# A change to a kernel

A Trainium2 kernel in raw Bass. Each change is traced through the code before it is run; then its result is given, and at the end why.

## The inputs

From the reference program:

~~~python
D_MODEL = 1024
BATCH = 1
SEQ = 512
DEPTH = 1
HEAD_DIM = 64
N_HEADS_SB = 8
N_HEADS_FOX = 8
D_SB = N_HEADS_SB * HEAD_DIM
D_FOX = N_HEADS_FOX * HEAD_DIM
D_MIX = D_SB + D_FOX
D_IN = 3 * D_SB + 3 * D_FOX + N_HEADS_FOX
D_FF = 2816
D_PLE = 256
BLOCK_Q = 128
EPS = 1e-6
FFN_RES_WEIGHT = 0.5
FORGET_BIAS_INIT = 3.0
kernel_name = "hybrid_stickbreak_fox_macaron_block"
_drawn_inputs = setup_inputs
def setup_inputs(seed: int = 0) -> dict:
    key = jax.random.key(seed)
    ks = iter(jax.random.split(key, 32))
    def dense(shape, fan_in):
        return jax.random.normal(next(ks), (DEPTH,) + shape, jnp.float32) * (fan_in ** -0.5)
    def gain(dim):
        return 1.0 + 0.02 * jax.random.normal(next(ks), (DEPTH, dim), jnp.float32)
    inp = {}
    inp["x"] = jax.random.normal(next(ks), (BATCH, SEQ, D_MODEL), jnp.float32)
    inp["p"] = jax.random.normal(next(ks), (DEPTH, BATCH, SEQ, D_PLE), jnp.float32)
    inp["ffn1_pre_g"] = gain(D_MODEL)
    inp["ffn1_w_gate"] = dense((D_MODEL, D_FF), D_MODEL)
    inp["ffn1_w_up"] = dense((D_MODEL, D_FF), D_MODEL)
    inp["ffn1_w_down"] = dense((D_FF, D_MODEL), D_FF)
    inp["ffn1_post_g"] = gain(D_MODEL)
    inp["mix_pre_g"] = gain(D_MODEL)
    inp["w_in"] = dense((D_MODEL, D_IN), D_MODEL)
    inp["b_forget"] = FORGET_BIAS_INIT + 0.5 * jax.random.normal(next(ks), (DEPTH, N_HEADS_FOX), jnp.float32)
    inp["sb_group_g"] = gain(D_SB)
    inp["fox_group_g"] = gain(D_FOX)
    inp["w_out"] = dense((D_MIX, D_MODEL), D_MIX)
    inp["mix_post_g"] = gain(D_MODEL)
    inp["ffn2_pre_g"] = gain(D_MODEL)
    inp["ffn2_w_gate"] = dense((D_MODEL, D_FF), D_MODEL)
    inp["ffn2_w_up"] = dense((D_MODEL, D_FF), D_MODEL)
    inp["ffn2_w_down"] = dense((D_FF, D_MODEL), D_FF)
    inp["ffn2_post_g"] = gain(D_MODEL)
    inp["ple_pre_g"] = gain(D_MODEL)
    inp["w_ple_gate"] = dense((D_MODEL, D_MODEL), D_MODEL)
    inp["w_ple_proj"] = dense((D_PLE, D_MODEL), D_PLE)
    inp["ple_post_g"] = gain(D_MODEL)
    return inp
def setup_inputs(seed=0):
    import zlib
    import numpy as np
    out = dict(_drawn_inputs(seed))
    spreads = {}
    factors = {'ffn1_pre_g': 3.938,
     'ffn1_post_g': 5.565,
     'mix_pre_g': 3.333,
     'sb_group_g': 23.919,
     'fox_group_g': 24.442,
     'mix_post_g': 12.32,
     'ffn2_pre_g': 24.019,
     'ffn2_post_g': 37.685,
     'ple_pre_g': 33.9,
     'ple_post_g': 24.111}
    for name, (base, spread) in spreads.items():
        noise = np.random.default_rng([zlib.crc32(name.encode()), seed]).standard_normal(out[name].shape)
        drawn = base * np.exp(spread * noise) if base else spread * noise
        out[name] = __import__('jax').numpy.asarray(drawn.astype(out[name].dtype))
    for name, factor in factors.items():
        out[name] = (out[name] * factor).astype(out[name].dtype)
    return out
~~~

## The kernel

This version passes the check below. Parts that the changes do not touch are left out, as marked.

~~~python
import concourse.bass as bass
from concourse import mybir
from contextlib import ExitStack
P = 128
SEQ = 512
D = 1024
DC = D // P
FF = 2816
FC = FF // P
HEADS = 8
HD = 64
TILES = HEADS // 2
D_PLE = 256
TB = SEQ // P
EPS = 1e-6
MASKED = -1e30
GAINS = [("ffn1_pre_g", 8), ("ffn1_post_g", 8), ("mix_pre_g", 8), ("sb_group_g", 4), ("fox_group_g", 4),
         ("mix_post_g", 8), ("ffn2_pre_g", 8), ("ffn2_post_g", 8), ("ple_pre_g", 8)]
GAIN_AT = {}
GAIN_ROWS = 0
for _name, _rows in GAINS:
    GAIN_AT[_name] = GAIN_ROWS
    GAIN_ROWS += _rows
SLOTS = 4
STEP_UNITS = 8
STEPS = FC // 2
UP_UNITS = STEPS * STEP_UNITS
DOWN_UNITS = 2 * FC
TILE_UNITS = 12
PARTS = DC
PAIR_UNITS = 3
OUT_UNITS = PARTS + PAIR_UNITS * (DC // 2)
EARLY = 6
FIRST_AHEAD = [(), (), (), (), (0,), (1,), (2, 3), (4, 5)]
TAIL_STEPS = 2
BODY_STEPS = STEPS - TAIL_STEPS
TAIL_UNITS = 4 * TAIL_STEPS
PLE_UNITS = 20
U_UP = [0, UP_UNITS + DOWN_UNITS + TILES * TILE_UNITS + OUT_UNITS]
U_DOWN = [u + UP_UNITS for u in U_UP]
U_MIX = U_DOWN[0] + DOWN_UNITS
U_OUT = U_MIX + TILES * TILE_UNITS
U_PAIR = U_OUT + PARTS
UNITS = U_DOWN[1] + DOWN_UNITS
MIX_PAIRS = [(0, 1), (2, 5), (3, 4)]
MIX_FIRST = [(0, 0), (0, 1), (1, 0), (1, 1), (0, 2), (1, 2), (2, 0), (2, 1), (3, 0), (2, 2), (3, 2), (3, 1)]
MIX_BANK = [5, 6, 7, 0, 1, 4]
Z_AT = {0: (0, 0, 512), 1: (1, 0, 384), 3: (1, 384, 128), 2: (2, 0, 256)}
Z_BANKS = [[0], [1, 3], [2]]
Z_W = [512, 512, 256]
Z_COLS = sum(Z_W)
PART_BANKS = [[(4, 7), (4,), (1,)], [(7,), (4, 0), (1,)]]
PART_AT = [[(0, 1), (2,), (3,)], [(4,), (5, 6), (7,)]]
L_AT = {3: (0, 0, 512), 2: (1, 0, 384), 0: (1, 384, 128), 1: (2, 0, 256)}
PROJ_BANK = [5, 6, 7, 4] * 2
GATE_BANK = [4, 5, 6, 7] * 2
XT_BANK = [1, 2, 3, 0] * 2
N_FFN1_PRE, N_FFN1_POST, N_MIX_PRE, N_SB, N_FOX, N_MIX_POST, N_FFN2_PRE, N_FFN2_POST, N_PLE_PRE = range(9)
def build(nc, t, out):
    f32, f32r = mybir.dt.float32, mybir.dt.float32r
    ALU, ACT, AX = mybir.AluOpType, mybir.ActivationFunctionType, mybir.AxisListType.X
    MUL, ADD, SUB, MAX, MIN = ALU.mult, ALU.add, ALU.subtract, ALU.max, ALU.min
    def ds(start, size):
        return bass.ds(start, size)
    with ExitStack() as ctx:
        def sb(name, shape, dt=f32):
            return ctx.enter_context(nc.sbuf_tensor(name, shape, dt))
        def sem(name):
            return ctx.enter_context(nc.semaphore(name))
        def plain(ap):
            return ap.bitcast(f32)
        xT = sb("xT", [P, DC, SEQ])
        xg = sb("xg", [P, 2, DC, SEQ], f32r)
# ... lines 74 to 78 left out
        sq = sb("sq", [P, 2, SEQ])
# ... lines 80 to 88 left out
        stat = sb("stat", [P, 4, TB])
        cols = sb("cols", [P, 4, TB])
        ident_r, tri_r, full_r, mask_sb, mask_fx = (const_r[:, i, :] for i in range(5))
        H = [big[:, 0:FC, :], big[:, FC:2 * FC, :]]
# ... lines 93 to 104 left out
        w_ple = [big[:, 0:PLE_UNITS, :], big[:, FC:FC + PLE_UNITS, :]]
# ... lines 106 to 109 left out
        sig = gu
        g_post = scratch[:, 2048:3072]
        p_in = scratch[:, 5120:6144].rearrange("p (b n) -> p b n", n=D_PLE)
        pT = [scratch[:, 4096 + i * SEQ:4096 + (i + 1) * SEQ] for i in range(2)]
        e_tok = [w_raw[:, i, :] for i in range(TB)] + [scratch[:, 4096 + i * SEQ:4096 + (i + 1) * SEQ] for i in range(TB)]
# ... lines 115 to 125 left out
        bank = [ctx.enter_context(nc.psum_tensor(f"bank{i}", [P, SEQ], f32)) for i in range(8)]
        Z, O_BANK, G_BANK, L_BANKS, T_BANK = bank[0:3], bank[3], bank[4], [bank[5], bank[6]], bank[7]
# ... lines 128 to 147 left out
            "z_done", "absz", "exp_z", "lnz", "sp_full", "sp_hi", "sp_lo", "tri_done", "a_exp", "a_hi", "a_lo"))
        aug_ready, l_done, neg_max, p_exp, rcp, p_scaled, pt_done, pt_hi, pt_lo = map(sem, (
            "aug_ready", "l_done", "neg_max", "p_exp", "rcp", "p_scaled", "pt_done", "pt_hi", "pt_lo"))
        o_done, o_hi, o_out = sem("o_done"), sem("o_hi"), sem("o_out")
        part_hi, part_lo = sem("part_hi"), sem("part_lo")
        fox_done, y_half, y_out = sem("fox_done"), sem("y_half"), sem("y_out")
        p_t, p_copied, p_hi, p_lo = sem("p_t"), sem("p_copied"), sem("p_hi"), sem("p_lo")
        ple_loaded = [sem(f"ple_loaded{i}") for i in range(2)]
        ple_hi, ple_lo, g_post_loaded = sem("ple_hi"), sem("ple_lo"), sem("g_post_loaded")
        e_done, e_copied, gate_done, sig_done, e_out, e_squared, eg_out = map(sem, (
            "e_done", "e_copied", "gate_done", "sig_done", "e_out", "e_squared", "eg_out"))
        pre_ln, pre_ready, post_sum, post_ln, post_ready = map(sem, (
            "pre_ln", "pre_ready", "post_sum", "post_ln", "post_ready"))
        xt_done, out_ready = sem("xt_done"), sem("out_ready")
        out_stored = [sem(f"out_stored{i}") for i in range(4)]
        block = ctx.enter_context(nc.Block())
        @block.sync
        def _(sp):
            def load_gains(names, loaded):
                for name, rows in names:
                    sp.dma_start(gains_in[GAIN_AT[name]:GAIN_AT[name] + rows, :],
                                 t[name][0].rearrange("(c p) -> c p", p=P)).then_inc(loaded, 16)
            load_gains(GAINS[:1], first_gains_loaded)
            x_rows = t["x"][0].rearrange("(b p) d -> p b d", p=P)
            def load_x(half):
                c = slice(512 * half, 512 * half + 512)
                sp.dma_start(x_in[:, :, c], x_rows[:, :, c]).then_inc(x_loaded[half], 16)
            load_x(0)
            w_in = t["w_in"][0].rearrange("(k p) n -> p k n", p=P)
            def load_unit(u, slot, src, k, size=4 * P):
                if not isinstance(u, int) or u >= SLOTS:
                    sp.wait_ge(w_lo, u - SLOTS + 1)
                dst = w_raw[:, slot, 0:size].rearrange("p (k n) -> p k n", k=k)
                sp.dma_start(dst, src).then_inc(raw_loaded[slot], 16)
            def load_up(f):
                w = [t[f"ffn{f + 1}_w_{kind}"][0].rearrange("(k p) n -> p k n", p=P) for kind in ("gate", "up")]
                def step_unit(s, j):
                    q, kind = divmod(j, 2)
                    load_unit(U_UP[f] + STEP_UNITS * s + j, j % SLOTS,
                              w[kind][:, 2 * q:2 * q + 2, ds(s * 256, 256)], 2)
                def step(s):
                    for j in range(STEP_UNITS):
                        step_unit(s, j)
# ... lines 191 to 204 left out
            def load_ple(i, slot, src):
                if not isinstance(i, int) or i >= 2:
                    sp.wait_ge(ple_lo, i - 1)
                sp.dma_start(ple_raw[slot].unsqueeze(1), src).then_inc(ple_loaded[slot], 16)
            def load_gates(step):
                for i in range(2):
                    load_ple(2 * step + i, i, w_pg[:, ds(step - 2, 1), 512 * i:512 * i + 512])
            def load_down(f):
                w = t[f"ffn{f + 1}_w_down"][0].rearrange("(k p) n -> p k n", p=P)
                def step(s):
                    for j in range(4):
                        half, c = divmod(j, 2)
                        load_unit(U_DOWN[f] + 4 * s + j, j,
                                  w[:, ds(2 * s + c, 1), 512 * half:512 * half + 512], 1)
# ... lines 219 to 221 left out
                else:
                    step(0)
                    step(1)
                    sp.wait_ge(h_lo_s, 4 * STEPS)
                    for s in range(1, 3):
                        if s > 1:
# ... lines 228 to 239 left out
            load_up(0)
            sp.dma_start(b_col[:, :], t["b_forget"][0].rearrange("(h o) -> h o", o=1)).then_inc(b_loaded, 16)
            sp.dma_start(wf_raw, w_in[:, :, 6 * 512:6 * 512 + HEADS]).then_inc(wf_loaded, 16)
            load_down(0)
            w_six = w_in[:, :, 0:6 * 512].rearrange("p k (c n) -> p k c n", n=512)
            for j, (kp, cp) in enumerate(MIX_FIRST):
                u = U_MIX + j
                sp.wait_ge(w_lo, u - SLOTS + 1)
                c0, c1 = MIX_PAIRS[cp]
                for k, loaded in enumerate((raw_loaded, raw_loaded_2nd)):
# ... lines 250 to 263 left out
                for q in range(2):
                    load_unit(u + 1 + q, (u + 1 + q) % SLOTS, w_out[:, TILES + 2 * q:TILES + 2 * q + 2, c], 2)
            load_up(1)
            sp.wait_ge(x_ready, 3 * DC)
            sp.dma_start(p_in, t["p"][0, 0].rearrange("(b p) d -> p b d", p=P)).then_inc(p_loaded, 16)
            load_down(1)
            load_gates(BODY_STEPS)
            sp.wait_ge(x_ready, 4 * DC)
            sp.dma_start(g_post, t["ple_post_g"][0].partition_broadcast(P)).then_inc(g_post_loaded, 16)
            for r in range(2 * TB):
                b, half = divmod(r, 2)
                sp.wait_ge(out_ready, r + 1)
                sp.dma_start(out[0, b * P:(b + 1) * P, 512 * half:512 * half + 512], sig[r % 4]).then_inc(out_stored[r % 4], 16)
            for i in range(4):
                sp.wait_ge(out_stored[i], 32)
        @block.gpsimd
        def _(pool):
            n = [0]
            def settle(ins):
                n[0] += 1
                ins.then_inc(zeroed, 1)
            settle(pool.memset(ident[:, :], 0.0))
            settle(pool.memset(const_in[:, 0, :], 0.0))
            settle(pool.memset(const_in[:, 1, :], -1.0))
            settle(pool.memset(const_in[:, 3, :], 0.0))
            settle(pool.memset(const_in[:, 4, :], 0.0))
            settle(pool.memset(pick[:, :, :], 0.0))
            pool.memset(const_in[:, 2, :], -1.0).then_inc(consts, 1)
            pool.memset(ones[:, :], 1.0).then_inc(consts, 1)
            pool.memset(eps_col[:, :], EPS).then_inc(consts, 1)
            pool.memset(plain(f4[:, :]), 0.0).then_inc(consts, 1)
            pool.wait_ge(zeroed, n[0])
            def select(m, sign, op, fill, base=0):
                return pool.affine_select(out=m, in_=m, compare_op=op, fill=fill, base=base,
                                          pattern=[[-sign, m.shape[-1]]], channel_multiplier=sign)
            select(ident[:, :], 1, ALU.not_equal, 1.0).then_inc(consts, 1)
            select(const_in[:, 0, :], 1, ALU.not_equal, 1.0).then_inc(consts, 1)
            select(const_in[:, 1, :], 1, ALU.is_ge, 0.0).then_inc(consts, 1)
            select(const_in[:, 3, :], -1, ALU.is_gt, MASKED).then_inc(consts, 1)
            select(const_in[:, 4, :], 1, ALU.is_ge, MASKED).then_inc(consts, 1)
            for i in range(4):
                if i % 2:
                    pool.wait_ge(consts, 9 + i)
                select(pick[:, i // 2, :], 1, ALU.not_equal, 1.0, base=-32 * i).then_inc(consts, 1)
            def add_squares(n, chunks=DC):
                if n:
                    pool.wait_ge(summed, n)
                pool.memset(acc[:, 0, :], 0.0).then_inc(acc_zero, 1)
                pool.wait_ge(acc_zero, n + 1)
                for k in range(chunks):
                    at = 8 * n + k
                    pool.wait_ge(squared, at + 1)
                    if at:
                        pool.wait_ge(added, at)
                    pool.tensor_tensor(acc[:, 0, :], acc[:, 0, :], sq[:, k % 2, :], ADD).then_inc(added, 1)
            add_squares(N_FFN1_PRE)
            pool.wait_ge(w_used, U_DOWN[0] + 24)
            for hh in range(2):
                pool.memset(plain(big[halves[1 - hh], 4 * hh:4 * hh + 4, :]), 0.0).then_inc(pad_zero, 1)
            pool.wait_ge(pad_zero, 2)
            for p in range(2):
                pool.memset(plain(wf_r[p]), 0.0).then_inc(wf_zero, 1)
        CONSTS = 13
        def w_slot(p, slot, first, size=P):
            return w_r[:, p, slot, first:first + size]
        @block.scalar
        def _(act):
            def split_hi(u, slot, after=None):
                if after is not None:
                    act.wait_ge(w_used, after)
                if isinstance(u, int):
                    act.wait_ge(raw_loaded[slot], 16 * (u // SLOTS + 1))
                    if U_MIX <= u < U_MIX + TILE_UNITS:
                        act.wait_ge(raw_loaded_2nd[slot], 16 * ((u - U_MIX) // SLOTS + 1))
                else:
                    act.wait_ge(raw_loaded[slot], u)
                act.activation(w_slot(0, slot, 0, 4 * P), w_raw[:, slot, :], ACT.Copy).then_inc(w_hi, 1)
            def ahead(base, i, stride, j):
                slot = (base + j) % SLOTS
                if isinstance(i, int):
                    u = base + stride * i + j
                    if u + SLOTS < UNITS:
                        split_hi(u + SLOTS, u % SLOTS, after=u + 1)
                else:
                    split_hi(16 * ((base + j) // SLOTS + 2) + i * (4 * stride), slot, after=base + j + 1 + stride * i)
            def squares(at, src, rows=slice(0, P), par=0):
                if not isinstance(at, int) or at >= 2:
                    act.wait_ge(added, at - 1)
                act.activation(sq[rows, par, :], src, ACT.Square).then_inc(squared, 1)
            def factor(n, slot, s_bank, count):
                act.wait_ge(summed, n + 1)
                act.activation(rms[:, slot, :], s_bank[:, :], ACT.Ln, bias=eps_col[:, :], scale=1.0 / count).then_inc(ln_done, 1)
                act.wait_ge(ln_done, n + 1)
                act.activation(rms[:, slot, :], rms[:, slot, :], ACT.Exp, scale=-0.5).then_inc(rms_ready, 1)
            def prep(stage, n, gain, used, between=None):
                g = GAIN_AT[gain]
                if used:
                    act.wait_ge(w_used, used)
                for k in range(DC):
                    act.wait_ge(x_ready, DC * stage + k + 1)
                    act.activation(xg[:, 0, k, :], xT[:, k, :], ACT.Copy, scale=gains[:, g + k:g + k + 1]).then_inc(xg_hi, 1)
                    squares(8 * n + k, xT[:, k, :], par=k % 2)
                    if between:
                        between(k)
# ... lines 368 to 390 left out
            def split_ple(i, slot, used):
                act.wait_ge(w_used, used)
                act.wait_ge(ple_loaded[slot], 8 * (i - slot) + 16)
                act.activation(w_ple[0][:, ds(i, 1), :], ple_raw[slot].unsqueeze(1), ACT.Copy).then_inc(ple_hi, 1)
            def down(f):
                n = N_FFN1_POST if f == 0 else N_FFN2_POST
                base = U_DOWN[f] + 4 * BODY_STEPS
                act.preload_act_table_set("natural_log_exp_and_others")
                def step(s):
                    if f == 1:
                        for i in range(2):
                            split_ple(2 * s - 2 + i, i, U_DOWN[f] + 4 * s)
                    for j in range(4):
                        ahead(U_DOWN[f], s, 4, j)
# ... lines 405 to 437 left out
            def qk_split(tile, kind):
                first = isinstance(tile, int) and tile == 0
                act.wait_ge(hold_ready, (2, 4)[kind] if first else 6 * tile + 3 * kind + 2)
                full, c, pads, cp = ((q_sb, 0, k_pad, 1), (k_fx, 4, q_pad, 3))[kind]
                act.activation(full[0], hold[:, c, :], ACT.Copy).then_inc(qk_hi, 1)
                for hh in range(2):
                    act.activation(pads[hh][0][halves[hh], :], hold[halves[hh], cp, :], ACT.Copy).then_inc(qk_hi, 1)
            def v_split(tile, kind):
                act.wait_ge(v_t, 2 * tile + kind + 1)
                act.activation(v_r[("v_sb", "v_fx")[kind]][0], (T_BANK, O_BANK)[kind][:, :], ACT.Copy).then_inc(v_hi, 1)
# ... lines 448 to 475 left out
            def mixer_tile(j, more):
                for hh in range(2):
                    hd = 2 * j + hh
                    rows = slice(HD * hh, HD * hh + HD)
                    def unit(x):
                        if more:
                            ahead(U_MIX + TILE_UNITS, j, TILE_UNITS, 6 * hh + x)
                        elif x % 2 == 0:
                            for r, b in zip(PART_AT[hh][x // 2], PART_BANKS[hh][x // 2]):
                                act.wait_ge(w_used, U_OUT + r + 1)
                                act.activation(xg[:, 0, r, :], bank[b][:, :], ACT.Copy).then_inc(part_hi, 1)
                                ahead(U_OUT, 0, 0, r)
                    for b in range(3):
# ... lines 489 to 491 left out
                        act.wait_ge(absz, 3 * hd + b + 1)
                        act.activation(e, e, ACT.Exp, scale=-1.0).then_inc(exp_z, 1)
                        act.wait_ge(exp_z, 3 * hd + b + 1)
                        act.activation(e, e, ACT.Ln, bias=1.0).then_inc(lnz, 1)
# ... lines 496 to 501 left out
                    def softmax_exp(i, b):
                        lb, at, w = L_AT[b]
                        src = L_BANKS[lb % 2][:, at:at + w]
                        first = 512 * lb + at
                        act.wait_ge(neg_max, 4 * hd + (1, 3, 3, 4)[i])
                        act.activation(pr[:, first:first + w], src, ACT.Exp, bias=stat[:, 0, b:b + 1],
                                       accum_out=stat[:, 1, b:b + 1]).then_inc(p_exp, 1)
                    for i, b in enumerate((3, 2, 0)):
                        softmax_exp(i, b)
# ... lines 511 to 524 left out
                    def out_hi(kind, gain):
                        act.wait_ge(o_done, 2 * hd + kind + 2)
                        g = gains[rows, ds(GAIN_AT[gain] + j, 1)]
                        act.activation(oT[0][rows, ds(j + 4 * kind, 1), :], O_BANK[rows, :].unsqueeze(1), ACT.Copy,
                                       scale=g).then_inc(o_hi, 1)
                        squares(8 * N_SB + 2 * hd + kind, O_BANK[rows, :], rows, kind)
                    out_hi(0, "sb_group_g")
# ... lines 532 to 544 left out
            def early(base, stride):
                def between(k):
                    if k >= 2:
                        ahead(base, 0, stride, k - 2)
                return between
            def first_units(k):
                if k < SLOTS:
                    split_hi(k, k)
                for j in FIRST_AHEAD[k]:
                    ahead(U_UP[0], 0, STEP_UNITS, j)
# ... lines 555 to 578 left out
            def e_copy(r):
                act.wait_ge(e_done, r + 1)
                half, b = divmod(r, TB)
                act.activation(e_tok[TB * half + b], bank[PROJ_BANK[r]][:, :], ACT.Copy).then_inc(e_copied, 1)
            def e_copies(k):
                for r in (2 * k + 1, 2 * k + 2):
                    if r < 2 * TB:
                        e_copy(r)
                if k == 5:
                    act.wait_ge(e_done, 2 * TB)
            act.wait_ge(w_lo, UNITS)
            e_copy(0)
            prep(3, N_PLE_PRE, "ple_pre_g", None, e_copies)
            act.wait_ge(summed, N_PLE_PRE + 1)
            act.activation(cols[:, 0, :], bank[0][:, 0:TB], ACT.Ln, bias=eps_col[:, :], scale=1.0 / D).then_inc(pre_ln, 1)
            act.wait_ge(pre_ln, 1)
            act.activation(cols[:, 0, :], cols[:, 0, :], ACT.Exp, scale=-0.5).then_inc(pre_ready, 1)
            act.wait_ge(pre_ready, 1)
            act.wait_ge(x_ready, 4 * DC)
            act.wait_ge(ple_lo, PLE_UNITS)
            act.wait_ge(added, 8 * N_PLE_PRE + 8)
            for b in range(TB):
                for half in range(2):
                    r = 2 * b + half
                    act.wait_ge(gate_done, r + 1)
                    if r >= 4:
                        act.wait_ge(out_stored[r % 4], 16)
                    act.activation(sig[r % 4], bank[GATE_BANK[r]][:, :], ACT.Sigmoid, scale=cols[:, 0, b:b + 1]).then_inc(sig_done, 1)
                act.preload_act_table_set("natural_log_exp_and_others")
                for half in range(2):
                    r = 2 * b + half
                    act.wait_ge(e_out, r + 1)
                    if r >= 2:
                        act.wait_ge(e_squared, r - 1)
                    act.activation(sq[:, half, :], e_tok[TB * half + b], ACT.Square,
                                   accum_out=cols[:, 1 + half, b:b + 1]).then_inc(e_squared, 1)
                act.wait_ge(post_sum, b + 1)
                act.activation(cols[:, 3, b:b + 1], cols[:, 3, b:b + 1], ACT.Ln, bias=eps_col[:, :], scale=1.0 / D).then_inc(post_ln, 1)
                act.wait_ge(post_ln, b + 1)
                act.activation(cols[:, 3, b:b + 1], cols[:, 3, b:b + 1], ACT.Exp, scale=-0.5).then_inc(post_ready, 1)
        @block.vector
        def _(dve):
            def lo_of(at, slot):
                dve.wait_ge(w_hi, at)
                dve.tensor_tensor(w_slot(1, slot, 0, 4 * P), w_raw[:, slot, :], plain(w_slot(0, slot, 0, 4 * P)),
                                  SUB).then_inc(w_lo, 1)
            def ahead(base, i, stride, j):
                if isinstance(i, int) and base + stride * i + j + SLOTS >= UNITS:
                    return
                slot = (base + j + (stride * i if isinstance(i, int) else 0)) % SLOTS
                lo_of(base + j + SLOTS + 1 + stride * i, slot)
            def zero_acc(n, slot):
                if n:
                    dve.wait_ge(summed, n)
                dve.memset(acc[:, slot, :], 0.0).then_inc(acc_zero, 1)
            def add(n_zero, at, slot=0, rows=slice(0, P), par=0):
                dve.wait_ge(acc_zero, n_zero)
                dve.wait_ge(squared, at + 1)
                if not isinstance(at, int) or at:
                    dve.wait_ge(added, at)
                dve.tensor_tensor(acc[rows, slot, :], acc[rows, slot, :], sq[rows, par, :], ADD).then_inc(added, 1)
            def low(stage, k, gain):
                g = GAIN_AT[gain]
                dve.wait_ge(xg_hi, DC * stage + k + 1)
                dve.scalar_tensor_tensor(xg[:, 1, k, :], xT[:, k, :], gains[:, g + k:g + k + 1],
                                         plain(xg[:, 0, k, :]), MUL, SUB).then_inc(xg_lo, 1)
            def into_x(stage, n, gain, source, pre_gain, between=None):
                g = GAIN_AT[gain]
                dve.wait_ge(rms_ready, n + 1)
                for m in range(DC):
# ... lines 649 to 656 left out
                    dve.wait_ge(y_scaled, at)
                    dve.tensor_tensor(xT[:, m, :], xT[:, m, :], tmp, ADD).then_inc(x_ready, 1)
                    if m:
                        add(n + 2, 8 * (n + 1) + m - 1, par=(m - 1) % 2)
# ... lines 661 to 666 left out
            def early(base, stride):
                def between(k):
                    if k >= 2:
                        ahead(base, 0, stride, k - 2)
                return between
            def up(f):
                n = N_FFN1_PRE if f == 0 else N_FFN2_PRE
                def step(s, st, first=False):
# ... lines 675 to 679 left out
                    done = U_UP[f] + STEP_UNITS + STEP_UNITS * s
                    dve.wait_ge(w_used, done)
                    for a in range(2):
                        dve.tensor_tensor(gu[a], banks[a][:, :], rms[:, 0, :], MUL).then_inc(gate_out, 1)
                    for a in range(2):
                        dve.tensor_tensor(gu[2 + a], banks[2 + a][:, :], rms[:, 0, :], MUL).then_inc(up_out, 1)
                    for a in range(2):
                        at = 2 * s + (2 * STEPS * f + a + 1)
                        dve.wait_ge(silu_done, at)
                        dve.wait_ge(up_out, at)
                        dve.tensor_tensor(gu[2 + a], gu[a], gu[2 + a], MUL).then_inc(h_f, 1)
                    for a in range(2):
                        at = 2 * s + (2 * STEPS * f + a + 1)
# ... lines 693 to 699 left out
            def ple_lo_row(i, slot):
                dve.wait_ge(ple_hi, i + 1)
                dve.tensor_tensor(w_ple[1][:, ds(i, 1), :], ple_raw[slot].unsqueeze(1), plain(w_ple[0][:, ds(i, 1), :]),
                                  SUB).then_inc(ple_lo, 1)
# ... lines 704 to 735 left out
            def hold_tile_column(c, src):
                scale = HD ** -0.5 if c in (0, 3) else 1.0
                dve.scalar_tensor_tensor(hold[:, c, :], src, scale, rms[:, 0, :], MUL, MUL).then_inc(hold_ready, 1)
            def qk_split(tile, kind):
                full, c, pads, cp = ((q_sb, 0, k_pad, 1), (k_fx, 4, q_pad, 3))[kind]
                dve.wait_ge(qk_hi, 6 * tile + (3 * kind + 1))
                dve.tensor_tensor(full[1], hold[:, c, :], plain(full[0]), SUB).then_inc(qk_lo, 1)
                for hh in range(2):
                    dve.wait_ge(qk_hi, 6 * tile + (3 * kind + hh + 2))
                    dve.tensor_tensor(pads[hh][1][halves[hh], :], hold[halves[hh], cp, :], plain(pads[hh][0][halves[hh], :]),
                                      SUB).then_inc(qk_lo, 1)
            def v_split(tile, kind):
                name = ("v_sb", "v_fx")[kind]
                dve.wait_ge(v_hi, 2 * tile + kind + 1)
                dve.tensor_tensor(v_r[name][1], (T_BANK, O_BANK)[kind][:, :], plain(v_r[name][0]), SUB).then_inc(v_lo, 1)
            def aug_rows(hd):
                for i in range(2):
                    dve.tensor_scalar(aug[i], plain(f4[:, :]), pick[:, i, ds(hd, 1)], pick[:, 1 - i, ds(hd, 1)],
                                      MUL, ADD).then_inc(aug_ready, 1)
# ... lines 755 to 765 left out
                def hold_pair(cp):
                    dve.wait_ge(w_used, U_MIX + MIX_FIRST.index((3, cp)) + 1)
                    for c in MIX_PAIRS[cp]:
                        hold_tile_column(c, bank[MIX_BANK[c]][:, :])
# ... lines 770 to 792 left out
            def mixer_tile(j, more):
                for hh in range(2):
                    hd = 2 * j + hh
                    rows = slice(HD * hh, HD * hh + HD)
                    def unit(x):
                        if more:
                            ahead(U_MIX + TILE_UNITS, j, TILE_UNITS, 6 * hh + x)
                        elif x % 2 == 0:
                            for r, b in zip(PART_AT[hh][x // 2], PART_BANKS[hh][x // 2]):
                                dve.wait_ge(part_hi, r + 1)
                                dve.tensor_tensor(xg[:, 1, r, :], bank[b][:, :], plain(xg[:, 0, r, :]), SUB).then_inc(part_lo, 1)
                                ahead(U_OUT, 0, 0, r)
                    def project_out(g):
                        if more:
                            dve.wait_ge(w_used, U_MIX + TILE_UNITS + 6 * hh + 2 * g + 2 + TILE_UNITS * j)
                            hold_tile_column(3 * hh + g, G_BANK[:, :])
# ... lines 809 to 818 left out
                    def softmax_max(b):
                        lb, at, w = L_AT[b]
                        dve.reduce_max(stat[:, 0, b:b + 1], L_BANKS[lb % 2][:, at:at + w], AX, negate=True).then_inc(neg_max, 1)
# ... lines 822 to 826 left out
                    def normalise(i, b):
                        lb, at, w = L_AT[b]
                        c = slice(512 * lb + at, 512 * lb + at + w)
                        dve.wait_ge(p_exp, 4 * hd + i + 1)
                        dve.reciprocal(stat[:, 2, b:b + 1], stat[:, 1, b:b + 1]).then_inc(rcp, 1)
                        dve.wait_ge(rcp, 4 * hd + i + 1)
                        dve.tensor_scalar(pr[:, c], pr[:, c], stat[:, 2, b:b + 1], None, MUL).then_inc(p_scaled, 1)
                    project_out(0)
                    for i, b in enumerate((3, 2, 0)):
# ... lines 836 to 853 left out
                    def out_lo(kind, gain):
                        at = 8 * N_SB + 2 * hd + kind
                        dve.wait_ge(o_hi, 2 * hd + kind + 1)
                        dve.wait_ge(squared, at + 1)
                        dve.scalar_tensor_tensor(oT[1][rows, ds(j + 4 * kind, 1), :].squeeze(1), O_BANK[rows, :],
                                                 gains[rows, ds(GAIN_AT[gain] + j, 1)],
                                                 plain(oT[0][rows, ds(j + 4 * kind, 1), :].squeeze(1)), MUL, SUB).then_inc(o_out, 1)
                        add(N_FOX + 1, at, slot=kind, rows=rows, par=kind)
                    out_lo(0, "sb_group_g")
# ... lines 863 to 889 left out
            for name in ("ffn1_post_g", "ffn2_post_g"):
                post = gains[:, GAIN_AT[name]:GAIN_AT[name] + DC]
                dve.tensor_scalar(post, post, 0.5, None, MUL).then_inc(gains_ready, 1)
            up(0)
            down(0)
# ... lines 895 to 901 left out
            for i in range(DC // 2):
                base = U_PAIR + PAIR_UNITS * i
                banks = bank[4 * (i % 2):4 * (i % 2) + 4]
                def out_half(half, a):
                    dve.tensor_tensor(gu[2 * a + half], banks[2 * half + a][:, :], rms[:, half, :], MUL).then_inc(y_half, 1)
                ahead(base, 0, 0, 0)
                if i == 0:
# ... lines 909 to 920 left out
                for a in range(2):
# ... lines 922 to 926 left out
                    dve.wait_ge(y_half, 4 * i + 3 + a)
                    dve.tensor_tensor(y_sb[:, 2 * i + a, :], gu[2 * a], gu[2 * a + 1], ADD).then_inc(y_out, 1)
                if i == DC // 2 - 1:
                    for a in range(2):
                        add(N_MIX_POST + 1, 8 * N_MIX_POST + 2 * i + a, par=a)
                ahead(base, 0, 0, 2)
            into_x(2, N_MIX_POST, "mix_post_g", lambda m: y_sb[:, m, :], "ffn2_pre_g", early(U_UP[1], STEP_UNITS))
            up(1)
            down(1)
            into_x(3, N_FFN2_POST, "ffn2_post_g", lambda m: y_low[:, m, :] if m < 4 else bank[m - 4][:, :],
                   "ple_pre_g")
            dve.wait_ge(g_post_loaded, 16)
            dve.wait_ge(e_copied, 2 * TB)
            for b in range(TB):
                for half in range(2):
                    r = 2 * b + half
                    dve.wait_ge(sig_done, r + 1)
                    dve.tensor_tensor(e_tok[TB * half + b], e_tok[TB * half + b], sig[r % 4], MUL).then_inc(e_out, 1)
                    dve.wait_ge(e_out, r + 1)
                    dve.tensor_tensor(sig[r % 4], e_tok[TB * half + b], g_post[:, 512 * half:512 * half + 512], MUL)\
                       .then_inc(eg_out, 1)
                dve.wait_ge(e_squared, 2 * b + 2)
                dve.tensor_tensor(cols[:, 3, b:b + 1], cols[:, 1, b:b + 1], cols[:, 2, b:b + 1], ADD).then_inc(post_sum, 1)
                dve.wait_ge(eg_out, 2 * b + 2)
                dve.wait_ge(post_ready, b + 1)
                for half in range(2):
                    r = 2 * b + half
                    dve.wait_ge(xt_done, r + 1)
                    dve.scalar_tensor_tensor(sig[r % 4], sig[r % 4], cols[:, 3, b:b + 1], bank[XT_BANK[r]][:, :], MUL, ADD)\
                       .then_inc(out_ready, 1)
        @block.tensor
        def _(pe):
            def product(dst, w_hi_ap, w_lo_ap, m_hi, m_lo, start, stop):
                pe.matmul(dst, w_hi_ap, m_hi, start=start, stop=False, skip_group_check=True)
                pe.matmul(dst, w_lo_ap, m_hi, start=False, stop=False, skip_group_check=True)
                return pe.matmul(dst, w_hi_ap, m_lo, start=False, stop=stop, skip_group_check=True)
            def blocks(dst, slot, col, m_hi, m_lo, start, stop):
                return product(dst, w_slot(0, slot, col), w_slot(1, slot, col), m_hi, m_lo, start, stop)
            def first_blocks(k_at, dsts, slot, cols):
                pe.wait_ge(xg_hi, k_at + 1)
                for dst, col in zip(dsts, cols):
                    pe.matmul(dst, w_slot(0, slot, col), xg[:, 0, 0, :], start=True, stop=False, skip_group_check=True)
                    pe.matmul(dst, w_slot(1, slot, col), xg[:, 0, 0, :], start=False, stop=False, skip_group_check=True)
                pe.wait_ge(xg_lo, k_at + 1)
                for dst, col in zip(dsts, cols):
                    pe.matmul(dst, w_slot(0, slot, col), xg[:, 1, 0, :], start=False, stop=False, skip_group_check=True)
            def sum_rows(n, s_bank, slot=0):
                pe.wait_ge(added, 8 * n + 8)
                pe.matmul(s_bank[:, :], ones[:, :], acc[:, slot, :], start=True, stop=True).then_inc(summed, 1)
            def x_in_transpose(half):
                pe.wait_ge(x_loaded[half], 16)
                for k in range(4 * half, 4 * half + 4):
                    if k == 7:
                        pe.wait_ge(gains_ready, 1)
                    for b in range(TB):
                        last = pe.transpose(bank[k][:, b * P:(b + 1) * P], x_in[:, b, k * P:(k + 1) * P], ident[:, :])
                    last.then_inc(x_t, 1)
# ... lines 984 to 1034 left out
                def unit(u, slot, chunk, half, start=False, stop=False):
                    pe.wait_ge(w_lo, u + 1)
                    pe.wait_ge(h_lo_s, 2 * STEPS * f + 1 + chunk)
                    hid = [x[:, ds(chunk, 1), :].squeeze(1) for x in H]
                    for mm in range(4):
                        last = blocks(bank[(4 * half + mm + 4) % 8][:, :], slot, P * mm, hid[0], hid[1], start, stop)
                        if stop and mm < 3:
                            last.then_inc(y_done, 1)
                    last.then_inc(w_used, 1)
# ... lines 1044 to 1094 left out
            def v_transpose(kind):
                c, b = ((2, T_BANK), (5, O_BANK))[kind]
                for s in range(TB):
                    last = pe.transpose(b[:, s * P:(s + 1) * P], hold[:, c, s * P:(s + 1) * P], ident[:, :])
                last.then_inc(v_t, 1)
# ... lines 1100 to 1144 left out
                    def logits(b):
                        lb, at, w = L_AT[b]
                        lbank = L_BANKS[lb % 2]
                        dst = lbank[:, at:at + w]
                        qf = q_pad[hh]
                        product(dst, qf[0][:, b * P:(b + 1) * P], qf[1][:, b * P:(b + 1) * P],
                                k_fx[0][:, 0:w], k_fx[1][:, 0:w], at == 0, False)
                        pe.matmul(dst, aug[0][:, b * P:(b + 1) * P], aug[1][:, 0:w], start=False, stop=False, skip_group_check=True)
                        return pe.matmul(lbank[:, at + b * P:at + (b + 1) * P], ident_r, mask_fx, start=False, stop=True,
                                         skip_group_check=True)
# ... lines 1155 to 1179 left out
                    def weigh(v, a):
                        for c in range(TB):
                            b, at, w = Z_AT[c]
                            first = 512 * b + at
                            last = product(O_BANK[:, c * P:SEQ], v[0][:, c * P:(c + 1) * P], v[1][:, c * P:(c + 1) * P],
                                           a[0][:, first:first + w], a[1][:, first:first + w], c == 0, c == TB - 1)
                        last.then_inc(o_done, 1)
# ... lines 1187 to 1268 left out
                pe.wait_ge(ple_lo, 2 * half + 2)
                if r == 3:
                    pe.wait_ge(ln_done, N_FFN2_POST + 1)
                if r >= 4:
                    pe.wait_ge(e_copied, r - 3)
                for k in range(2):
                    last = product(bank[PROJ_BANK[r]][:, :], pT_r[0][:, k, tok], pT_r[1][:, k, tok],
                                   w_ple[0][:, 2 * half + k, :], w_ple[1][:, 2 * half + k, :], k == 0, k == 1)
                last.then_inc(e_done, 1)
            def gate(r, k):
                b, half = divmod(r, 2)
                tok = slice(b * P, (b + 1) * P)
                row = 4 + 2 * k + half
                last = product(bank[GATE_BANK[r]][:, :], xg[:, 0, k, tok], xg[:, 1, k, tok], w_ple[0][:, row, :],
                               w_ple[1][:, row, :], k == 0, k == DC - 1)
                if k == DC - 1:
                    last.then_inc(gate_done, 1)
            def x_transpose(r):
                b, half = divmod(r, 2)
                for k in range(4):
                    last = pe.transpose(bank[XT_BANK[r]][:, k * P:(k + 1) * P], xT[:, 4 * half + k, b * P:(b + 1) * P],
                                        ident[:, :])
                last.then_inc(xt_done, 1)
            pe.wait_ge(e_copied, 2 * TB)
            for k in range(DC):
                pe.wait_ge(xg_lo, 3 * DC + k + 1)
# ... lines 1295 to 1298 left out
            for b in range(TB):
                last = pe.matmul(bank[0][:, b:b + 1], acc[:, 0, b * P:(b + 1) * P], ones[:, 0:1], start=True, stop=True)
            last.then_inc(summed, 1)
            for r in range(4):
                if XT_BANK[r] == 0:
                    pe.wait_ge(pre_ln, 1)
                x_transpose(r)
            for r in range(4, 8):
                pe.wait_ge(sig_done, r - 3)
                for k in range(DC):
                    gate(r, k)
                for x in {5: (4, 5), 6: (6, 7)}.get(r, ()):
                    pe.wait_ge(out_ready, x - 3)
                    x_transpose(x)
NAMES = ["x", "p", "ffn1_pre_g", "ffn1_w_gate", "ffn1_w_up", "ffn1_w_down", "ffn1_post_g", "mix_pre_g", "w_in",
         "b_forget", "sb_group_g", "fox_group_g", "w_out", "mix_post_g", "ffn2_pre_g", "ffn2_w_gate", "ffn2_w_up",
         "ffn2_w_down", "ffn2_post_g", "ple_pre_g", "w_ple_gate", "w_ple_proj", "ple_post_g"]
def kernel(**inputs):
    import numpy as np
    import concourse.bacc as bacc
    from concourse.bass_utils import run_bass_kernel_spmd
    nc = bacc.Bacc("TRN2", target_bir_lowering=False, num_devices=1)
    arrays, tensors = {}, {}
    for name in NAMES:
        arrays[f"in_{name}"] = np.ascontiguousarray(inputs[name])
        tensors[name] = nc.dram_tensor(f"in_{name}", arrays[f"in_{name}"].shape, mybir.dt.float32, kind="ExternalInput").ap()
    out = nc.dram_tensor("out_x", (1, SEQ, D), mybir.dt.float32, kind="ExternalOutput").ap()
# ... lines 1326 to 1329 left out
~~~

## The check

Each version is built for the chip and then run in the instruction-level simulator with its race detector on. The run must end, and the outputs must be finite and agree with the reference within bounds. A version can fail by a data race, a semaphore race, a deadlock, NaN or inf, wrong values, a read of memory that it has not written, or a refusal by the build. The simulator fills memory that was never written with NaN and refuses most reads of bytes that still belong to an earlier tile. The race detector takes semaphore waits and drains, with what follows from them, as order. Queue order serves between TensorE's matmuls and transposes, except in the row-tile case below; on another engine it does not order a compute instruction's write after an earlier compute instruction's read, whatever the distance. It also counts as data races, when nothing orders them, two engines on one PSUM bank and 32-partition quadrant, reads included; two matmuls from different row tiles of one tiling mode into one bank and quadrant; and two Pool instructions in which different Q7 cores both read or both write the same 16 partitions, the cores being counted from each operand's start partition. A wait on an engine's compute instruction covers its earlier compute instructions. Most reads of SBUF or PSUM bytes last written under another tensor's name are refused, padding included.

## Change 1, to the kernel above

~~~diff
--- before.py
+++ after.py
@@ -55,6 +55,7 @@
 PROJ_BANK = [5, 6, 7, 4] * 2
 GATE_BANK = [4, 5, 6, 7] * 2
 XT_BANK = [1, 2, 3, 0] * 2
+LAST_COLS = [slice(0, 256), slice(256, 512)]
 N_FFN1_PRE, N_FFN1_POST, N_MIX_PRE, N_SB, N_FOX, N_MIX_POST, N_FFN2_PRE, N_FFN2_POST, N_PLE_PRE = range(9)
 def build(nc, t, out):
     f32, f32r = mybir.dt.float32, mybir.dt.float32r
@@ -154,6 +155,7 @@
         p_t, p_copied, p_hi, p_lo = sem("p_t"), sem("p_copied"), sem("p_hi"), sem("p_lo")
         ple_loaded = [sem(f"ple_loaded{i}") for i in range(2)]
         ple_hi, ple_lo, g_post_loaded = sem("ple_hi"), sem("ple_lo"), sem("g_post_loaded")
+        post_part = sem("post_part")
         e_done, e_copied, gate_done, sig_done, e_out, e_squared, eg_out = map(sem, (
             "e_done", "e_copied", "gate_done", "sig_done", "e_out", "e_squared", "eg_out"))
         pre_ln, pre_ready, post_sum, post_ln, post_ready = map(sem, (
@@ -270,12 +272,15 @@
             load_gates(BODY_STEPS)
             sp.wait_ge(x_ready, 4 * DC)
             sp.dma_start(g_post, t["ple_post_g"][0].partition_broadcast(P)).then_inc(g_post_loaded, 16)
-            for r in range(2 * TB):
+            for r in range(2 * TB - 1):
                 b, half = divmod(r, 2)
                 sp.wait_ge(out_ready, r + 1)
                 sp.dma_start(out[0, b * P:(b + 1) * P, 512 * half:512 * half + 512], sig[r % 4]).then_inc(out_stored[r % 4], 16)
+            for i, c in enumerate(LAST_COLS):
+                sp.wait_ge(out_ready, 2 * TB + i)
+                sp.dma_start(out[0, SEQ - P:SEQ, 512 + c.start:512 + c.stop], sig[3][:, c]).then_inc(out_stored[3], 16)
             for i in range(4):
-                sp.wait_ge(out_stored[i], 32)
+                sp.wait_ge(out_stored[i], 48 if i == 3 else 32)
         @block.gpsimd
         def _(pool):
             n = [0]
@@ -598,20 +603,31 @@
             act.wait_ge(ple_lo, PLE_UNITS)
             act.wait_ge(added, 8 * N_PLE_PRE + 8)
             for b in range(TB):
-                for half in range(2):
-                    r = 2 * b + half
-                    act.wait_ge(gate_done, r + 1)
+                last = b == TB - 1
+                def sigmoid(r, c=slice(0, SEQ), done=0):
+                    act.wait_ge(gate_done, r + 1 + done)
                     if r >= 4:
                         act.wait_ge(out_stored[r % 4], 16)
-                    act.activation(sig[r % 4], bank[GATE_BANK[r]][:, :], ACT.Sigmoid, scale=cols[:, 0, b:b + 1]).then_inc(sig_done, 1)
-                act.preload_act_table_set("natural_log_exp_and_others")
-                for half in range(2):
-                    r = 2 * b + half
+                    act.activation(sig[r % 4][:, c], bank[GATE_BANK[r]][:, c], ACT.Sigmoid,
+                                   scale=cols[:, 0, b:b + 1]).then_inc(sig_done, 1)
+                def square(r):
+                    half = r % 2
                     act.wait_ge(e_out, r + 1)
                     if r >= 2:
                         act.wait_ge(e_squared, r - 1)
                     act.activation(sq[:, half, :], e_tok[TB * half + b], ACT.Square,
                                    accum_out=cols[:, 1 + half, b:b + 1]).then_inc(e_squared, 1)
+                sigmoid(2 * b)
+                if last:
+                    square(2 * b)
+                    for i, c in enumerate(LAST_COLS):
+                        sigmoid(2 * b + 1, c, i)
+                else:
+                    sigmoid(2 * b + 1)
+                act.preload_act_table_set("natural_log_exp_and_others")
+                if not last:
+                    square(2 * b)
+                    square(2 * b + 1)
                 act.wait_ge(post_sum, b + 1)
                 act.activation(cols[:, 3, b:b + 1], cols[:, 3, b:b + 1], ACT.Ln, bias=eps_col[:, :], scale=1.0 / D).then_inc(post_ln, 1)
                 act.wait_ge(post_ln, b + 1)
@@ -938,22 +954,50 @@
             dve.wait_ge(g_post_loaded, 16)
             dve.wait_ge(e_copied, 2 * TB)
             for b in range(TB):
-                for half in range(2):
-                    r = 2 * b + half
-                    dve.wait_ge(sig_done, r + 1)
-                    dve.tensor_tensor(e_tok[TB * half + b], e_tok[TB * half + b], sig[r % 4], MUL).then_inc(e_out, 1)
-                    dve.wait_ge(e_out, r + 1)
-                    dve.tensor_tensor(sig[r % 4], e_tok[TB * half + b], g_post[:, 512 * half:512 * half + 512], MUL)\
-                       .then_inc(eg_out, 1)
-                dve.wait_ge(e_squared, 2 * b + 2)
-                dve.tensor_tensor(cols[:, 3, b:b + 1], cols[:, 1, b:b + 1], cols[:, 2, b:b + 1], ADD).then_inc(post_sum, 1)
-                dve.wait_ge(eg_out, 2 * b + 2)
+                last = b == TB - 1
+                def gated(r, c=slice(0, SEQ), done=0):
+                    half = r % 2
+                    dve.wait_ge(sig_done, r + 1 + done)
+                    dve.tensor_tensor(e_tok[TB * half + b][:, c], e_tok[TB * half + b][:, c], sig[r % 4][:, c],
+                                      MUL).then_inc(e_out, 1)
+                    dve.wait_ge(e_out, r + 1 + done)
+                def gained(r, c=slice(0, SEQ)):
+                    half = r % 2
+                    dve.tensor_tensor(sig[r % 4][:, c], e_tok[TB * half + b][:, c],
+                                      g_post[:, 512 * half + c.start:512 * half + c.stop], MUL).then_inc(eg_out, 1)
+                def finish(r, c=slice(0, SEQ)):
+                    dve.scalar_tensor_tensor(sig[r % 4][:, c], sig[r % 4][:, c], cols[:, 3, b:b + 1], bank[XT_BANK[r]][:, c],
+                                             MUL, ADD).then_inc(out_ready, 1)
+                gated(2 * b)
+                gained(2 * b)
+                if last:
+                    r = 2 * b + 1
+                    for i, c in enumerate(LAST_COLS):
+                        gated(r, c, i)
+                        e = e_tok[TB + b][:, c]
+                        dve.scalar_tensor_tensor(sq[:, 1, c], e, 1.0, e, MUL, MUL, accum_out=stat[:, 0, i:i + 1])\
+                           .then_inc(e_squared, 1)
+                        if i == 0:
+                            gained(r, c)
+                            dve.wait_ge(e_squared, 2 * b + 2)
+                            dve.tensor_tensor(cols[:, 2, b:b + 1], cols[:, 1, b:b + 1], stat[:, 0, 0:1], ADD)\
+                               .then_inc(post_part, 1)
+                    dve.wait_ge(e_squared, 2 * b + 3)
+                    dve.wait_ge(post_part, 1)
+                    dve.tensor_tensor(cols[:, 3, b:b + 1], cols[:, 2, b:b + 1], stat[:, 0, 1:2], ADD).then_inc(post_sum, 1)
+                    gained(r, LAST_COLS[1])
+                else:
+                    gated(2 * b + 1)
+                    gained(2 * b + 1)
+                    dve.wait_ge(e_squared, 2 * b + 2)
+                    dve.tensor_tensor(cols[:, 3, b:b + 1], cols[:, 1, b:b + 1], cols[:, 2, b:b + 1], ADD).then_inc(post_sum, 1)
+                dve.wait_ge(eg_out, 2 * b + 2 + last)
                 dve.wait_ge(post_ready, b + 1)
-                for half in range(2):
-                    r = 2 * b + half
-                    dve.wait_ge(xt_done, r + 1)
-                    dve.scalar_tensor_tensor(sig[r % 4], sig[r % 4], cols[:, 3, b:b + 1], bank[XT_BANK[r]][:, :], MUL, ADD)\
-                       .then_inc(out_ready, 1)
+                dve.wait_ge(xt_done, 2 * b + 1)
+                finish(2 * b)
+                dve.wait_ge(xt_done, 2 * b + 2)
+                for c in LAST_COLS if last else (slice(0, SEQ),):
+                    finish(2 * b + 1, c)
         @block.tensor
         def _(pe):
             def product(dst, w_hi_ap, w_lo_ap, m_hi, m_lo, start, stop):
@@ -1275,12 +1319,12 @@
                     last = product(bank[PROJ_BANK[r]][:, :], pT_r[0][:, k, tok], pT_r[1][:, k, tok],
                                    w_ple[0][:, 2 * half + k, :], w_ple[1][:, 2 * half + k, :], k == 0, k == 1)
                 last.then_inc(e_done, 1)
-            def gate(r, k):
+            def gate(r, k, c=slice(0, SEQ)):
                 b, half = divmod(r, 2)
                 tok = slice(b * P, (b + 1) * P)
                 row = 4 + 2 * k + half
-                last = product(bank[GATE_BANK[r]][:, :], xg[:, 0, k, tok], xg[:, 1, k, tok], w_ple[0][:, row, :],
-                               w_ple[1][:, row, :], k == 0, k == DC - 1)
+                last = product(bank[GATE_BANK[r]][:, c], xg[:, 0, k, tok], xg[:, 1, k, tok], w_ple[0][:, row, c],
+                               w_ple[1][:, row, c], k == 0 and c.start == 0, k == DC - 1)
                 if k == DC - 1:
                     last.then_inc(gate_done, 1)
             def x_transpose(r):
@@ -1305,9 +1349,10 @@
                 x_transpose(r)
             for r in range(4, 8):
                 pe.wait_ge(sig_done, r - 3)
-                for k in range(DC):
-                    gate(r, k)
-                for x in {5: (4, 5), 6: (6, 7)}.get(r, ()):
+                for c in LAST_COLS if r == 2 * TB - 1 else (slice(0, SEQ),):
+                    for k in range(DC):
+                        gate(r, k, c)
+                for x in {5: (4, 5), 7: (6, 7)}.get(r, ()):
                     pe.wait_ge(out_ready, x - 3)
                     x_transpose(x)
 NAMES = ["x", "p", "ffn1_pre_g", "ffn1_w_gate", "ffn1_w_up", "ffn1_w_down", "ffn1_post_g", "mix_pre_g", "w_in",
~~~

### Trace

1. Hunks in order.
 - `LAST_COLS`: two 256-column slices of one 512-column chunk.
 - Semaphore `post_part` is added.
 - SP: stores for r = 0..6 stay; r = 7 becomes two stores of `sig[3][:, c]`, waiting `out_ready` 8 and 9, both adding to `out_stored[3]`; the final wait for i = 3 is 48.
 - ACT: for b = 3, the order is `sigmoid(6)`, `square(6)`, two column-half sigmoids of `bank[GATE_BANK[7]]`, table preload, then Ln/Exp.
 - DVE: for b = 3, gating, squaring, gain and finish of r = 7 run in halves; the new scratch is `sq[:, 1, c]`, `stat[:, 0, 0:2]`, `cols[:, 2, 3]`; DVE now also increments `e_squared`.
 - PE: `gate(r, k, c)` takes columns, start only for `c.start == 0`; r = 7 runs k = 0..7 for each half.
 - PE: transposes 6 and 7 move from after r = 6 to after r = 7.

2. Output stores. `out_ready` gets one increment per `finish`: r = 0..6 gives 7, then the halves of r = 7 give 8 and 9. SP waits `2 * TB + i` = 8, 9. The DRAM columns are 512..768 and 768..1024 of rows 384..511, which match `sig[3]` columns 0..256 and 256..512. `out_stored[3]` receives 16 from r = 3 and 32 from the two halves, 48 in all. The two halves share one semaphore in flight, and the Trainium skill's "DMA: Bandwidth & Descriptors" page warns about intermediate values there. The only wait after them is for the full 48, which no subset can meet. ACT's earlier wait for 16 comes before either half is issued, since each needs `post_ready` 4, later on ACT. The store counts agree.

3. Does `e_squared` become ambiguous with two incrementers? After b = 2 it is 6, and DVE has waited `2*2+2` = 6. ACT `square(6)` waits 5 and adds one, giving 7. DVE's first half adds its increment after `sig_done` 8, from `sigmoid(7, c0)`, which ACT issues after `square(6)`. DVE waits 8 with only its i = 0 increment issued, so 6 + ACT's one + DVE's one are all required. The wait for `2 * b + 3` = 9 needs every increment. No other set of increments reaches those values.

4. Other counters for b = 3. `sig_done`: r = 6 gives 7, halves 8 and 9; `gated` waits r + 1 + done = 7, 8, 9. `e_out`: the same values, each wait directly after its increment. ACT `square(6)` waits `e_out` 7, and DVE can supply this after `sigmoid(6)`, so moving the square before the second sigmoid makes no cycle. `eg_out`: 7, then 8 from the i = 0 `gained`, then 9; the wait is `2 * b + 2 + last` = 9. `post_sum` becomes 4, matching ACT's b + 1.

5. New DVE buffers. `sq[:, 1, c]` was last written by ACT `square(5)`; DVE's wait for `e_squared` 6 in trip b = 2 orders the overwrite. The sources of the squaring are `e_tok[TB + 3][:, c]`, written by the same engine, with `e_out` waited on. `stat[:, 0, 0]` is written with increment 8 and read after the wait for 8; `stat[:, 0, 1]` with 9 and read after 9. `cols[:, 2, 3]` is written under `post_part` and read after its wait; in trip 3 ACT no longer writes it, since only `square(6)` runs and it writes `cols[:, 1, 3]`. All operands are fp32 SBUF tensors starting at partition 0. The values sum the same squares as before.

6. Sigmoid and gain overlap. Can `gained(7, c0)` write `sig[3][:, 0:256]` while ACT writes `sig[3][:, 256:512]`? Columns are disjoint and the tensor is in SBUF. ACT's write of c1 is awaited by `sig_done` 9 before DVE reads it. The old `sig[3]` store is covered by `out_stored[3]` 16. No byte is shared unordered.

7. Accumulation flags. For r = 7, bank `GATE_BANK[7]` = 7. The first half has `start` at k = 0, clearing the whole bank's written-bits per the Trainium skill's "PSUM — Partial Sum Buffer". The second half starts with `start=False` at column 256: its bits are clear, so k = 0's first matmul overwrites and later ones add. The first half's data is not disturbed. Values would be correct.

8. Does the ACT read of bank 7 have order with the PE's second-half writes? The PE loop is
 `for c in LAST_COLS ...: for k in range(DC): gate(r, k, c)`.
 Before it, only `pe.wait_ge(sig_done, r - 3)` = 4 is waited. After k = 7 of c = 0:256, `last.then_inc(gate_done, 1)` brings `gate_done` to 8. With no wait, PE goes on to 24 matmuls into `bank[7][:, 256:512]`, and `gate_done` reaches 9 at their end.
 ACT `sigmoid(7, slice(0, 256), 0)` waits `gate_done` >= r + 1 + done = 8, and `out_stored[3]` >= 16, which concerns r = 3's store. It then reads `bank[7][:, 0:256]` on all 128 partitions.
 Nothing orders that read against the 24 second-half matmuls: ACT waits for 8 rather than 9, and PE does not wait for `sig_done` 8 before the second half. Columns differ, but bank and all four quadrants are the same. The PSUM page says that different addresses of one bank and quadrant still collide for a TensorE write and a ScalarE read, and the check counts it.
 Could an indirect path order it? ACT's sigmoid(7) also follows `square(6)`, hence `e_out` 7, `sig_done` 7 and `gate_done` 7; none of these is after the second half of r = 7. Reading before PE's writes is not enforced either. The pair is unordered.

9. Second half sigmoid: waits `gate_done` 9, after all matmuls into bank 7, so that read is safe.

10. Moved transposes. `XT_BANK[6]` = 3, with `out_ready` 3 covering `finish(2)`, its last reader. `XT_BANK[7]` = 0, with `out_ready` 4 covering `finish(3)`. Trip b = 2 uses transposes 4 and 5, issued after r = 5, so it does not need 6 or 7. DVE's trip b = 3 waits `xt_done` 7 and 8, which PE reaches after r = 7 with no dependence on trip 3's outputs. No cycle arises. PE writing banks 3 and 0 does not touch bank 7, so it gives no added conflict.

11. DVE finish halves read bank 0 after `xt_done` 8 with no later PE write to bank 0; ACT does not read bank 0 then. This is clean.

12. Weighing. Counters, buffers and flags hold. The conflict of step 8 is present on every schedule as an unordered pair, and it is the usual timing too, since PE continues directly with the second half. The run ends normally otherwise, so no hang or wrong value precedes it. The forecast is a data race: a ScalarE read of bank 7 against TensorE writes to bank 7.

Verdict before the run: it fails with a data race (chance of passing: 4 in 100).

### Result

The version failed with a data race.

~~~text
PsumBankConflict: PSUM bank conflict (core 0): Activation READ(bank7) and the earlier PE WRITE(bank7) both use PSUM bank 7, partitions 0-31, and nothing orders them: the earlier instruction is PE instruction #5069 and engine Activation is only synchronized with PE instructions through #5046.
Prior Instruction I-7057 :  PE Matmult out=[dt.float32@bank7_set+256:[[512, 128], [1, 256]]] in=[dt.float32r@big_set+9984:[[22528, 128], [1, 256]], dt.float32r@xg_set+8064:[[8192, 128], [1, 128]]] start_tensor_calc=False stop_tensor_calc=False tile_size=(128, 128) tile_position=(0, 0) 
Current Instruction I-2052 : ACT Activation wait:S[out_stored3]>=16 out=[dt.float32@scratch_set+1536:[[6912, 128], [1, 256]]] in=[dt.float32@bank7_set:[[512, 128], [1, 256]], 0, dt.float32@cols_set+3:[[16, 128], [1, 1]], 0] func=ActivationFunctionType.Sigmoid  update:S[sig_done]++1
~~~

## Trying a fix

Step 8 found this fault: the Activation READ(bank7) is `sigmoid(7, c0)`, and PE #5069 writes bank 7 from column 256, past #5046. The second half needs its own bank. Bank 4 serves once `sig_done` 5 ends `sigmoid(4)`; waiting on bank 7 would serialise the halves.

~~~diff
--- before.py
+++ after.py
@@ -54,5 +54,5 @@
 L_AT = {3: (0, 0, 512), 2: (1, 0, 384), 0: (1, 384, 128), 1: (2, 0, 256)}
 PROJ_BANK = [5, 6, 7, 4] * 2
-GATE_BANK = [4, 5, 6, 7] * 2
+GATE_BANK = [4, 5, 6, 7] * 2 + [4]
 XT_BANK = [1, 2, 3, 0] * 2
 LAST_COLS = [slice(0, 256), slice(256, 512)]
@@ -609,5 +609,5 @@
                     if r >= 4:
                         act.wait_ge(out_stored[r % 4], 16)
-                    act.activation(sig[r % 4][:, c], bank[GATE_BANK[r]][:, c], ACT.Sigmoid,
+                    act.activation(sig[r % 4][:, c], bank[GATE_BANK[r + done]][:, c], ACT.Sigmoid,
                                    scale=cols[:, 0, b:b + 1]).then_inc(sig_done, 1)
                 def square(r):
@@ -1324,6 +1324,6 @@
                 tok = slice(b * P, (b + 1) * P)
                 row = 4 + 2 * k + half
-                last = product(bank[GATE_BANK[r]][:, c], xg[:, 0, k, tok], xg[:, 1, k, tok], w_ple[0][:, row, c],
-                               w_ple[1][:, row, c], k == 0 and c.start == 0, k == DC - 1)
+                last = product(bank[GATE_BANK[r + (c.start > 0)]][:, c], xg[:, 0, k, tok], xg[:, 1, k, tok], w_ple[0][:, row, c],
+                               w_ple[1][:, row, c], k == 0, k == DC - 1)
                 if k == DC - 1:
                     last.then_inc(gate_done, 1)
@@ -1349,6 +1349,6 @@
                 x_transpose(r)
             for r in range(4, 8):
-                pe.wait_ge(sig_done, r - 3)
                 for c in LAST_COLS if r == 2 * TB - 1 else (slice(0, SEQ),):
+                    pe.wait_ge(sig_done, r - 3 + (c.start > 0))
                     for k in range(DC):
                         gate(r, k, c)
~~~

The first-half sigmoid reads bank 7 while PE writes bank 4, whose last reader `sigmoid(4)` is covered by `sig_done` 5. That wait makes no cycle: `sigmoid(4)` needs `gate_done` 5 and trips 0 and 1, whose transposes PE issued earlier. With a bank of its own the second half takes `start` at its k = 0, clearing the bits that `gate(4, k)` left. The remaining risk is a hidden fault in the DVE squaring with `accum_out`; passing is likely. Chance of passing: 88 in 100.

The patched version passed the check.

The run confirms that the race is gone and that the `accum_out` squaring passes the check; the patched version was not run on a chip. The patch cures the fault and keeps the early sigmoid of the first half. What it adds is one more use of bank 4 and a PE wait for `sig_done` 5 before the second half. No hunk was tested alone.

## Why change 1 failed

The deciding rule, from the Trainium skill's "PSUM — Partial Sum Buffer", is that two engines must not be in one bank and quadrant at a time, whatever the columns. Before the change `gate_done` 8 came after all matmuls into bank 7, so ACT's read was ordered behind every one of them.

On a chip the skill page gives `PSUM_COLLISION` and mostly wrong read data when such accesses coincide, so harm is real; no chip run is shown.

The trace in hindsight. The forecast of the trace was right, and step 8 decided it. The patched version keeps the shared `e_squared` counting, the two stores on `out_stored[3]` and the moved transposes, so the check accepts what steps 2, 3 and 10 concluded. The point of step 7 about starting only once held for one shared bank; the patched version uses two banks and starts in each.

To carry over. When a matmul output is split into column halves so that ScalarE or VectorE can read the first half early, check that PE's later half goes to a different PSUM bank or waits for that read; disjoint columns of one bank and quadrant give no protection.
